# Hybrid GLA / pooling / memory-attention block: start-up order of the weight fold and memory norm, and moving the output-weight split into the first block

A Trainium2 kernel in raw Bass, reviewed for correctness before it was run.

## The reference

~~~python
import jax, jax.numpy as jnp
from jax import lax
import numpy as np
D_MODEL = 1024
BATCH = 1
SEQ = 4096
DEPTH = 1
N_MEM = 256
D_MIX = D_MODEL
D_GLA = D_MIX // 2
GLA_HEADS = 4
GLA_DK = (D_GLA // 2) // GLA_HEADS
GLA_DV = D_GLA // GLA_HEADS
GLA_RANK = 16
GLA_NORMALIZER = 16.0
CHUNK = 64
D_POOL = D_MIX // 4
POOL_WINDOWS = (2, 4, 8, 16)
POOL_GROUP = D_POOL // len(POOL_WINDOWS)
D_MEM = D_MIX - D_GLA - D_POOL
MEM_HEADS = 4
MEM_DH = D_MEM // MEM_HEADS
EPS = 1e-6
SPLIT_SIZES = (
    GLA_HEADS * GLA_DK,
    GLA_HEADS * GLA_DK,
    D_GLA,
    GLA_RANK,
    D_GLA,
    D_POOL,
    D_POOL,
    D_MEM,
    D_MEM,
)
D_IN = int(sum(SPLIT_SIZES))
SPLIT_IDX = [int(i) for i in np.cumsum(SPLIT_SIZES)[:-1]]
kernel_name = "hybrid_gla_pool_memxattn_block"
def rmsnorm(x, g):
    x32 = x.astype(jnp.float32)
    y = x32 * lax.rsqrt(jnp.mean(x32 * x32, axis=-1, keepdims=True) + EPS)
    return (y * g.astype(jnp.float32)).astype(x.dtype)
def gla_chunked(q, k, v, gk):
    B, T, H, dk = q.shape
    dv = v.shape[-1]
    n = T // CHUNK
    def to_chunks(a):
        return a.astype(jnp.float32).reshape(B, n, CHUNK, H, a.shape[-1]).transpose(0, 3, 1, 2, 4)
    q, k, v, gk = to_chunks(q) * (dk ** -0.5), to_chunks(k), to_chunks(v), to_chunks(gk)
    b = jnp.cumsum(gk, axis=3)
    q_d = q * jnp.exp(b)
    k_d = k * jnp.exp(-b)
    scores = jnp.einsum('bhnid,bhnjd->bhnij', q_d, k_d)
    tril = jnp.tril(jnp.ones((CHUNK, CHUNK), dtype=bool))
    scores = jnp.where(tril, scores, 0.0)
    o_intra = jnp.einsum('bhnij,bhnje->bhnie', scores, v)
    b_last = b[:, :, :, -1:, :]
    k_end = k * jnp.exp(b_last - b)
    chunk_state = jnp.einsum('bhncd,bhnce->bhnde', k_end, v)
    chunk_decay = jnp.exp(b_last[:, :, :, 0, :])
    def step(S, inp):
        dec, cs = inp
        return dec[..., None] * S + cs, S
    S0 = jnp.zeros((B, H, dk, dv), jnp.float32)
    _, S_prev = lax.scan(step, S0, (jnp.moveaxis(chunk_decay, 2, 0), jnp.moveaxis(chunk_state, 2, 0)))
    S_prev = jnp.moveaxis(S_prev, 0, 2)
    o_inter = jnp.einsum('bhncd,bhnde->bhnce', q_d, S_prev)
    o = o_intra + o_inter
    return o.transpose(0, 2, 3, 1, 4).reshape(B, T, H, dv)
def multiscale_pool(u):
    B, T, _ = u.shape
    u32 = u.astype(jnp.float32)
    cs = jnp.cumsum(u32, axis=1)
    W = max(POOL_WINDOWS)
    cs_pad = jnp.concatenate([jnp.zeros((B, W, D_POOL), jnp.float32), cs], axis=1)
    pos = jnp.arange(T)
    outs = []
    for g, w in enumerate(POOL_WINDOWS):
        lo, hi = g * POOL_GROUP, (g + 1) * POOL_GROUP
        c_now = cs[:, :, lo:hi]
        c_prev = cs_pad[:, W - w:W - w + T, lo:hi]
        count = jnp.minimum(pos + 1, w).astype(jnp.float32)[None, :, None]
        outs.append((c_now - c_prev) / count - u32[:, :, lo:hi])
    return jnp.stack(outs, axis=2)
def memory_attention(q_mem, mem_n, w_mem_kv):
    B, T, _ = q_mem.shape
    M = mem_n.shape[1]
    kv = mem_n @ w_mem_kv
    k_m, v_m = jnp.split(kv, 2, axis=-1)
    q = q_mem.reshape(B, T, MEM_HEADS, MEM_DH)
    k_m = k_m.reshape(B, M, MEM_HEADS, MEM_DH)
    v_m = v_m.reshape(B, M, MEM_HEADS, MEM_DH)
    s = jnp.einsum('bthd,bmhd->bhtm', q.astype(jnp.float32), k_m.astype(jnp.float32)) * (MEM_DH ** -0.5)
    p = jax.nn.softmax(s, axis=-1)
    o = jnp.einsum('bhtm,bmhd->bthd', p, v_m.astype(jnp.float32))
    return o.reshape(B, T, D_MEM)
def setup_inputs(seed: int = 0) -> dict:
    key = jax.random.key(seed)
    ks = jax.random.split(key, 14)
    f = jnp.float32
    return {
        "x": jax.random.normal(ks[0], (BATCH, SEQ, D_MODEL), f),
        "mem": jax.random.normal(ks[1], (BATCH, N_MEM, D_MODEL), f),
        "norm_g": 1.0 + 0.02 * jax.random.normal(ks[2], (D_MODEL,), f),
        "w_in": jax.random.normal(ks[3], (D_MODEL, D_IN), f) * D_MODEL ** -0.5,
        "w_gk_up": jax.random.normal(ks[4], (GLA_RANK, GLA_HEADS * GLA_DK), f) * GLA_RANK ** -0.5,
        "b_gk": 0.01 * jax.random.normal(ks[5], (GLA_HEADS * GLA_DK,), f),
        "gla_norm_g": 1.0 + 0.02 * jax.random.normal(ks[6], (GLA_DV,), f),
        "pool_w": jax.random.normal(ks[7], (len(POOL_WINDOWS), POOL_GROUP, POOL_GROUP), f) * POOL_GROUP ** -0.5,
        "pool_scale": 1.0 + 0.02 * jax.random.normal(ks[8], (D_POOL,), f),
        "mem_norm_g": 1.0 + 0.02 * jax.random.normal(ks[9], (D_MODEL,), f),
        "w_mem_kv": jax.random.normal(ks[10], (D_MODEL, 2 * D_MEM), f) * D_MODEL ** -0.5,
        "w_out": jax.random.normal(ks[11], (D_MIX, D_MODEL), f) * D_MIX ** -0.5,
        "final_g": 1.0 + 0.02 * jax.random.normal(ks[12], (D_MODEL,), f),
    }
def reference(x, mem, norm_g, w_in, w_gk_up, b_gk, gla_norm_g, pool_w, pool_scale,
              mem_norm_g, w_mem_kv, w_out, final_g):
    B, T, _ = x.shape
    dt = x.dtype
    mem_n = rmsnorm(mem, mem_norm_g)
    for _layer in range(DEPTH):
        h = rmsnorm(x, norm_g)
        proj = h @ w_in
        q_g, k_g, v_g, gk_lr, gate_g, u_p, gate_p, q_m, gate_m = jnp.split(proj, SPLIT_IDX, axis=-1)
        gk_logit = (gk_lr @ w_gk_up + b_gk).astype(jnp.float32)
        gk = jax.nn.log_sigmoid(gk_logit) / GLA_NORMALIZER
        o_gla = gla_chunked(q_g.reshape(B, T, GLA_HEADS, GLA_DK),
                            k_g.reshape(B, T, GLA_HEADS, GLA_DK),
                            v_g.reshape(B, T, GLA_HEADS, GLA_DV),
                            gk.reshape(B, T, GLA_HEADS, GLA_DK))
        o_gla = rmsnorm(o_gla, gla_norm_g).reshape(B, T, D_GLA)
        o_gla = (o_gla * jax.nn.silu(gate_g.astype(jnp.float32))).astype(dt)
        pooled = multiscale_pool(u_p)
        o_pool = jnp.einsum('btgp,gpq->btgq', pooled, pool_w.astype(jnp.float32)).reshape(B, T, D_POOL)
        o_pool = (o_pool * pool_scale.astype(jnp.float32) * jax.nn.silu(gate_p.astype(jnp.float32))).astype(dt)
        o_mem = memory_attention(q_m, mem_n, w_mem_kv)
        o_mem = (o_mem * jax.nn.silu(gate_m.astype(jnp.float32))).astype(dt)
        mixed = jnp.concatenate([o_gla, o_pool, o_mem], axis=-1)
        x = x + mixed @ w_out
    return rmsnorm(x, final_g)
_drawn_inputs = setup_inputs
def setup_inputs(seed=0):
    import zlib
    import numpy as np
    out = dict(_drawn_inputs(seed))
    spreads = {}
    factors = {'norm_g': 3.26,
     'b_gk': 52.401,
     'gla_norm_g': 194.51,
     'pool_scale': 110.64,
     'mem_norm_g': 63.144,
     'final_g': 24.219}
    for name, (base, spread) in spreads.items():
        noise = np.random.default_rng([zlib.crc32(name.encode()), seed]).standard_normal(out[name].shape)
        drawn = base * np.exp(spread * noise) if base else spread * noise
        out[name] = __import__('jax').numpy.asarray(drawn.astype(out[name].dtype))
    for name, factor in factors.items():
        out[name] = (out[name] * factor).astype(out[name].dtype)
    return out
~~~

## The kernel before

This version passed the check below.

Parts that the change does not touch are left out, as marked.

~~~python
from contextlib import ExitStack
import numpy as np
import concourse.bass as bass
from concourse import mybir
ALU = mybir.AluOpType
ACT = mybir.ActivationFunctionType
AX = mybir.AxisListType
F32 = mybir.dt.float32
F16 = mybir.dt.float16
I32 = mybir.dt.int32
BF16 = mybir.dt.bfloat16
RMAX = bass.bass_isa.ReduceOp.absmax
P = 128
D = 1024
KT = D // P
TB = 256
NT = TB // P
CHUNK = 64
NC = TB // CHUNK
HEADS = 4
DK = 64
DV = 128
RANK = 16
NPAIR = HEADS // 2
NMEM = 256
MT = NMEM // P
HALO = 16
EPS = 1e-6
NORMALIZER = 16.0
QSCALE = DK ** -0.5
MSCALE = 64 ** -0.5
CQ, CK, CV, CG, CU, CGP, CGM, CQM, CLR = 0, 256, 512, 1024, 1536, 1792, 2048, 2304, 2560
DIN = CLR + RANK
WIDE = CLR
TOP = 14
EXP_MASK = 0x7F800000
SCALE_FIELD = float((127 + TOP + 127) << 23)
INV_FIELD = float(-(TOP << 23))
TINY = 2.0 ** -100
XBITS = 10
MEM_AFTER = 5
EXP_LN = "natural_log_exp_and_others"
O_X, O_XN, O_MIX, O_T, O_U, O_QB = 0, 8192, 16384, 24576, 33024, 35200
O_KD, O_KE, O_V, O_WO, O_GATE = 39296, 41344, 43392, 47488, 80256
O_MHL, O_KAB, O_ST, O_S, O_Y, O_QM, O_END = 88448, 96640, 100736, 104832, 109952, 114048, 116096
O_TAIL = DIN * KT * 4
def hybrid_block(nc, xt, x, memt, w_in, w_ut, w_gk_up, vecs, pool_w, counts, w_mem, w_out, final_g, out):
    NB = xt.shape[0]
    ctx = ExitStack()
    with ctx:
        def sb(name, shape, dt):
            return ctx.enter_context(nc.sbuf_tensor(name, shape, dt))
        def sem(name):
            return ctx.enter_context(nc.semaphore(name))
# ... lines 55 to 119 left out
        S = view(O_S, [NC + 1, NPAIR, P], F32)
# ... lines 121 to 132 left out
        bank = [ctx.enter_context(nc.psum_tensor(f"bank{i}", [P, 512], F32)) for i in range(8)]
# ... lines 134 to 147 left out
        max_in, max_all, prep, hi_w, lo_w, hi_v, hi_o, lo_o, scaled = (
            sem(n) for n in ("max_in", "max_all", "prep", "hi_w", "lo_w", "hi_v", "hi_o", "lo_o", "scaled"))
        low_rank = sem("low_rank")
        pe_lr, pe_q, pe_k, pe_logit, pe_v, pe_p2, pe_out, pe_ket, pe_sc, pe_ms, pe_st, pe_rb, pe_pt, pe_o, pe_msq, pe_pv = (
# ... lines 152 to 170 left out
        def run_blocks(eng, step, tail):
            step(0, True, False)
            with eng.Fori(1, NB - 1) as i:
                step(i, False, False)
            step(NB - 1, False, True)
            tail(NB)
        @block.sync
        def _(sp):
            sp.dma_start(vec[:, 0:26], vecs).then_inc(d_vec, 16)
            sp.dma_start(cnt[:, :, :], counts).then_inc(d_vec, 16)
            sp.dma_start(up2[0:RANK, :], w_gk_up).then_inc(d_vec, 16)
            sp.dma_start(up2[RANK:2 * RANK, :], w_gk_up).then_inc(d_vec, 16)
            sp.dma_start(fg[:, :], final_g.partition_broadcast(P)).then_inc(d_vec, 16)
            sp.dma_start(memb, memt).then_inc(d_mem, 16)
            sp.dma_start(wmraw, w_mem).then_inc(d_mem, 16)
            sp.dma_start(wut, w_ut).then_inc(d_wut, 16)
            sp.wait_ge(cleared, 1)
            for g in range(4):
                h = g % 2
                sp.dma_start(pwb[64 * h:64 * h + 64, g // 2, 64 * h:64 * h + 64], pool_w[g]).then_inc(d_wut, 16)
            for k in range(KT):
                sp.dma_start(wraw[:, k, 0:CU], w_in[:, k, 0:CU]).then_inc(d_w[k], 16)
                sp.dma_start(wraw[:, k, CGP:DIN], w_in[:, k, CU:DIN - 256]).then_inc(d_w[k], 16)
            sp.wait_ge(memk_done, 1)
            sp.wait_ge(memv_done, 1)
            sp.dma_start(woraw, w_out).then_inc(d_wout, 16)
            wait_split(sp, 0)
            sp.dma_start(xb, xt[0]).then_inc(d_x, 16)
            def outputs(j, t):
                rows = bass.ds(j * TB + t * P, P)
                if isinstance(j, int) and j == 0 and t == 0:
                    sp.wait_ge(lo_o, KT)
                    sp.wait_ge(hi_o, KT)
                else:
                    sp.wait_ge(d_store, (j * NT + t) * 16)
# ... lines 206 to 209 left out
                if not last:
                    sp.wait_ge(x_hi, 2 * (i + 1))
                    sp.wait_ge(x_lo, 2 * (i + 1))
                    sp.dma_start(xb, xt[i + 1] if first else xt[bass.ds(i + 1, 1)].rearrange(
                        "a p k t -> (a p) k t")).then_inc(d_x, 16)
                if not first:
                    for t in range(NT):
                        outputs(i - 1, t)
            def tail(n):
                for t in range(NT):
                    outputs(n - 1, t)
                sp.wait_ge(d_store, 16 * NT * n)
            run_blocks(sp, step, tail)
        @block.tensor
        def _(pe):
            pe.wait_ge(built, 3)
            pe.wait_ge(mem_sum, 3)
            nc.tensor.matmul(bank[0][:, 0:NMEM], ones[:, :], msq[:, 0, :], start=True, stop=True).then_inc(mem_ms, 1)
            pe.wait_ge(d_wut, 16 * 5)
            for k in range(KT):
                for g in range(2):
                    mm = nc.tensor.matmul(bank[4 + k // 2][:, (k % 2) * 256 + g * P:(k % 2) * 256 + g * P + P],
                                          wut[:, g, k * P:(k + 1) * P], pwb[:, g, :], start=True, stop=True)
            mm.then_inc(fold_done, 1)
            pe.wait_ge(mem_n, KT)
            for j in range(2):
                for k in range(KT):
                    mm = nc.tensor.matmul(bank[1][:, j * NMEM:(j + 1) * NMEM], wmraw[:, k, j * P:(j + 1) * P],
                                          memb[:, k, :], start=k == 0, stop=k == KT - 1)
            mm.then_inc(memk_done, 1)
            for j in range(MT):
                for k in range(KT):
                    mm = nc.tensor.matmul(bank[2][:, j * 256:(j + 1) * 256], memb[:, k, j * P:(j + 1) * P],
                                          wmraw[:, k, 256:512], start=k == 0, stop=k == KT - 1)
            mm.then_inc(memv_done, 1)
            def rms_sum(n):
                pe.wait_ge(sq_add, 3 * (n + 1))
                nc.tensor.matmul(bank[3][:, 0:TB], ones[:, :], sq[:, 0, :], start=True, stop=True).then_inc(pe_rb, 1)
            pe.wait_ge(memk_out, 2)
            rms_sum(0)
            def split(ap, tiles, parts):
                last = (tiles - 1, 2)
                for k in range(tiles):
                    for n, (a, b) in enumerate(((0, 0), (0, 1), (1, 0))):
                        lhs, rhs = parts(k, a, b)
                        mm = nc.tensor.matmul(ap, lhs, rhs, start=k == 0 and n == 0, stop=(k, n) == last)
                return mm
            def features(b, c0):
# ... lines 258 to 262 left out
            def out_proj(j, n):
# ... lines 264 to 269 left out
                split(bank[h][:, :], KT, lambda k, p, r: (mhl[:, p, k, t * P:(t + 1) * P],
                                                          wo[:, r, k, h * 512:(h + 1) * 512])).then_inc(pe_out, 1)
            def bank_free(i, first, b):
                if first:
                    return
                pe.wait_ge(y_add, 4 * i - 1 + b)
            def step(i, first, last):
# ... lines 277 to 282 left out
                for r in range(2):
                    for k in range(KT):
                        mm = nc.tensor.matmul(bank[0][0:2 * RANK, 0:TB], wlr[:, k, :], xn[:, r, k, :],
                                              start=r == 0 and k == 0, stop=r == 1 and k == KT - 1)
                mm.then_inc(pe_lr, 1)
# ... lines 288 to 291 left out
                for j in range(2):
                    mm = nc.tensor.matmul(bank[3][:, j * TB:(j + 1) * TB], up2[:, j * P:(j + 1) * P],
                                          lrs[0:2 * RANK, :], start=True, stop=True)
                mm.then_inc(pe_logit, 1)
                if not first:
# ... lines 297 to 306 left out
                features(3, CG + 256).then_inc(pe_p2, 1)
                for n, c in enumerate((CU, CGP, CGM, CQM)):
                    if n < 2:
                        pe.wait_ge(v_out, 2 * i + n + 1)
# ... lines 311 to 316 left out
                else:
                    pe.wait_ge(fold_out, 4)
                for t in range(NT):
                    for p in range(NPAIR):
# ... lines 321 to 333 left out
                def mem_scores(n):
# ... lines 335 to 339 left out
                    nc.tensor.matmul(bank[b][:, :], qm[:, p, t * P:(t + 1) * P], kmt[:, p, :, :],
                                     start=True, stop=True).then_inc(pe_ms, 1)
                def state(c, b):
                    t, odd = c // 2, c % 2
# ... lines 344 to 357 left out
                def head_out(p, b):
                    for t in range(NT):
                        for h in range(2):
                            nc.tensor.matmul(bank[b][:, h * TB + t * P:h * TB + (t + 1) * P],
                                             v[:, t, (2 * p + h) * DV:(2 * p + h + 1) * DV],
                                             sT[:, t, 2 * p + h, :], start=t == 0 and h == 0, stop=False,
                                             skip_group_check=True)
                    o3 = bank[b][:, :].rearrange("p (h t) -> p h t", h=2)
                    for c in range(NC):
                        mm = nc.tensor.matmul(o3[:, :, c * CHUNK:(c + 1) * CHUNK], S[:, c, p, :],
                                              qb[:, p, :, c * CHUNK:(c + 1) * CHUNK], start=False,
                                              stop=c == NC - 1, skip_group_check=True)
                    mm.then_inc(pe_o, 1)
                def head_ms(p):
                    pe.wait_ge(o_sq, 2 * i + p + 1)
                    nc.tensor.matmul(bank[6 + p][:, :], ones[:, :], osq[p], start=True,
                                     stop=True).then_inc(pe_msq, 1)
                def quarter(n):
                    if not first:
# ... lines 377 to 411 left out
                for h in range(HEADS):
                    p, r0 = h // 2, 64 * (h % 2)
                    ps = bank[2][r0:r0 + 64, p * TB:(p + 1) * TB]
                    for m in range(MT):
                        for n, (a, b) in enumerate(((0, 0), (0, 1), (1, 0))):
                            mm = nc.tensor.matmul(ps, vm[:, a, m, h * 64:(h + 1) * 64],
                                                  pt[:, p, ((h % 2) * MT + m) * 2 + b, :],
                                                  start=m == 0 and n == 0, stop=m == MT - 1 and n == 2)
                mm.then_inc(pe_pv, 1)
                quarter(3)
                head_ms(0)
                head_ms(1)
            def tail(n):
                for b in range(4):
                    if b < 2:
                        bank_free(n, False, b)
                    out_proj(n - 1, b)
            run_blocks(pe, step, tail)
        @block.scalar
        def _(act):
            nc.scalar.preload_act_table_set(EXP_LN)
            act.wait_ge(d_mem, 32)
            nc.scalar.activation(msq, memb, ACT.Square).then_inc(mem_sq, 1)
            act.wait_ge(mem_ms, 1)
            act.wait_ge(built, 3)
            nc.scalar.activation(rmem, bank[0][:, 0:NMEM], ACT.Ln, bias=eps[:, 0:1], scale=1.0 / D).then_inc(mem_ln, 1)
            act.wait_ge(mem_ln, 1)
            nc.scalar.activation(rmem, rmem, ACT.Exp, scale=-0.5).then_inc(mem_r, 1)
            act.wait_ge(fold_done, 1)
            for n in range(4):
                nc.scalar.activation(wraw[:, 2 * n:2 * n + 2, CU:CU + 256],
                                     bank[4 + n][:, :].rearrange("p (a b) -> p a b", a=2), ACT.Copy).then_inc(fold_out, 1)
            act.wait_ge(memk_done, 1)
            act.wait_ge(cleared, 2)
            for h in range(2):
                r = slice(64 * h, 64 * h + 64)
                nc.scalar.activation(kmt[r, :, h, :], bank[1][r, :].rearrange("p (a b) -> p a b", a=2),
                                     ACT.Copy).then_inc(memk_out, 1)
            act.wait_ge(memv_done, 1)
            nc.scalar.activation(vraw, bank[2][:, :].rearrange("p (a b) -> p a b", a=MT), ACT.Copy).then_inc(memv_out, 1)
            act.wait_ge(scaled, 2)
            nc.scalar.activation(vm[:, 0, :, :], vraw, ACT.Copy, scale=s_v).then_inc(hi_v, 1)
            def hi_tile(k):
                if k == 4:
                    act.wait_ge(prep, 1)
                nc.scalar.activation(whl[:, 0, k, :], wraw[:, k, 0:WIDE], ACT.Copy, scale=gs[:, k:k + 1]).then_inc(hi_w, 1)
            def squares(n):
                act.wait_ge(d_x, 16 * (n + 1))
                nc.scalar.activation(sq, xb, ACT.Square).then_inc(x_sq, 1)
            def rstd(n):
                act.wait_ge(pe_rb, n + 1)
                nc.scalar.activation(sq[:, 1, :], bank[3][:, 0:TB], ACT.Ln, bias=eps[:, 0:1],
                                     scale=1.0 / D).then_inc(rb_ln, 1)
                act.wait_ge(rb_ln, n + 1)
                nc.scalar.activation(sq[:, 1, :], sq[:, 1, :], ACT.Exp, bias=eps[:, 1:2],
                                     scale=-0.5).then_inc(rb_ok, 1)
            def x_parts(n):
                act.wait_ge(xn_ok, n + 1)
                if not isinstance(n, int) or n:
                    act.wait_ge(pe_pv, n)
                for h in range(2):
                    k = slice(h * KT // 2, (h + 1) * KT // 2)
                    nc.scalar.activation(xn[:, 0, k, :], xb[:, k, :], ACT.Copy).then_inc(x_hi, 1)
            for k in range(5):
                hi_tile(k)
            wait_split(act, 2)
            act.wait_ge(low_rank, 3)
            squares(0)
            for k in range(5, KT):
                hi_tile(k)
            rstd(0)
            x_parts(0)
            act.wait_ge(scaled, 3)
            for k in range(KT):
                nc.scalar.activation(wo[:, 0, k, :], woraw[:, k, :], ACT.Copy, scale=g_out[:, k:k + 1]).then_inc(hi_o, 1)
            def mixed_hi(n):
                act.wait_ge(m_sc, n + 1)
                nc.scalar.activation(mhl[:, 0, :, :], mixed, ACT.Copy, scale=s_m).then_inc(m_hi, 1)
            def norm_y(j, t):
                act.wait_ge(y_add, 4 * (j + 1) + 2 * t + 2)
                act.wait_ge(pe_ms, 4 * (j + 1))
                nc.scalar.activation(junk, yb, ACT.Square, accum_out=ysum[:, 0:1]).then_inc(y_sq, 1)
                act.wait_ge(y_sq, 2 * j + t + 1)
                nc.scalar.activation(yr[:, 1:2], ysum[:, 0:1], ACT.Ln, bias=eps[:, 0:1],
                                     scale=1.0 / D).then_inc(y_ln, 1)
                act.wait_ge(y_ln, 2 * j + t + 1)
                nc.scalar.activation(yr[:, 0:1], yr[:, 1:2], ACT.Exp, scale=-0.5).then_inc(y_r, 1)
            def step(i, first, last):
                act.wait_ge(pe_lr, i + 1)
                if not first:
                    act.wait_ge(mix_g, 2 * i)
                nc.scalar.activation(lrs[0:2 * RANK, :], bank[0][0:2 * RANK, 0:TB], ACT.Copy,
                                     scale=sc_in[0:2 * RANK, :]).then_inc(lr_out, 1)
                act.wait_ge(z_ok, 2 * (i + 1))
                nc.scalar.activation(ta, tm, ACT.Abs).then_inc(abs_ok, 1)
                act.wait_ge(abs_ok, i + 1)
                nc.scalar.activation(ta, ta, ACT.Exp, scale=-1.0).then_inc(expabs, 1)
                act.wait_ge(expabs, i + 1)
                nc.scalar.activation(ta, ta, ACT.Ln, bias=1.0).then_inc(softplus, 1)
                act.wait_ge(b_ok, 2 * (i + 1))
                nc.scalar.activation(te, tb, ACT.Exp, scale=1.0 / NORMALIZER).then_inc(eb_ok, 1)
                nc.scalar.activation(ta, tb, ACT.Exp, scale=-1.0 / NORMALIZER).then_inc(enb_ok, 1)
                act.wait_ge(bl_ok, i + 1)
                nc.scalar.activation(tm, tm, ACT.Exp, scale=1.0 / NORMALIZER).then_inc(ebl_ok, 1)
                for t in range(NT):
                    act.wait_ge(pe_v, 2 * i + t + 1)
                    nc.scalar.activation(v[:, t, :], bank[t][:, :], ACT.Copy, scale=sc_in).then_inc(v_out, 1)
                    if t == 0 and not first:
                        mixed_hi(i - 1)
                if first:
                    act.wait_ge(lo_o, KT)
                    act.wait_ge(hi_o, KT)
                def silu(n, b, g):
                    act.wait_ge(pe_p2, 6 * i + n)
                    nc.scalar.activation(gate[:, g:g + 2, :], bank[b][:, :].rearrange("p (a t) -> p a t", a=2),
                                         ACT.Silu, scale=sc_in).then_inc(p2_out, 1)
                silu(1, 2, 0)
                silu(2, 3, 2)
                act.wait_ge(pe_p2, 6 * i + 3)
                act.wait_ge(halo_ok, i + 1)
                nc.scalar.activation(ub[:, :, HALO:], bank[0][:, :].rearrange("p (a t) -> p a t", a=2), ACT.Copy,
                                     scale=sc_in).then_inc(p2_out, 1)
                silu(4, 1, 4)
                silu(5, 2, 6)
                nc.scalar.preload_act_table_set(EXP_LN)
                act.wait_ge(pe_p2, 6 * i + 6)
                if not first:
                    act.wait_ge(y_sq, 2 * (i - 1))
                nc.scalar.activation(qm, bank[3][:, :].rearrange("p (a t) -> p a t", a=2), ACT.Copy,
                                     scale=sc_in).then_inc(p2_out, 1)
                if not last:
                    if not first:
# ... lines 544 to 546 left out
                if first:
                    act.wait_ge(cleared, 4)
                for odd in range(2):
                    r = slice(64 * odd, 64 * odd + 64)
                    nc.scalar.activation(kab[r, odd, :, :], bank[4][r, :].rearrange("p (a b) -> p a b", b=P),
                                         ACT.Copy).then_inc(ket_out, 1)
                def p_exp_of(n):
                    act.wait_ge(nmax_ok, 4 * i + n + 1)
# ... lines 555 to 560 left out
                    for h in range(2):
                        a = nc.scalar.activation(pr[n % 2][:, h, :], bank[2 + n % 2][:, h * 256:(h + 1) * 256], ACT.Exp,
                                                 bias=nm[:, 2 * n + h:2 * n + h + 1], scale=MSCALE,
                                                 accum_out=psum_p[:, 2 * n + h:2 * n + h + 1])
                    a.then_inc(p_exp, 1)
                def p_hi_of(n):
                    act.wait_ge(pn_ok, 4 * i + n + 1)
                    if n >= 2:
                        act.wait_ge(pe_pt, 4 * i + n - 1)
                    nc.scalar.activation(phl[n % 2][:, 0, :, :], pr[n % 2], ACT.Copy).then_inc(p_hi, 1)
                p_exp_of(0)
                p_exp_of(1)
# ... lines 573 to 588 left out
                for p in range(NPAIR):
                    act.wait_ge(pe_msq, 2 * i + p + 1)
                    nc.scalar.activation(osq[p], bank[6 + p][:, :].rearrange("p (a t) -> p a t", a=2), ACT.Ln,
                                         bias=eps[:, 0:1], scale=1.0 / DV).then_inc(o_ln, 1)
                    act.wait_ge(o_ln, 2 * i + p + 1)
                    nc.scalar.activation(osq[p], osq[p], ACT.Exp, scale=-0.5).then_inc(o_r, 1)
                if not first:
                    norm_y(i - 1, 1)
            def tail(n):
                mixed_hi(n - 1)
                norm_y(n - 1, 0)
                norm_y(n - 1, 1)
            run_blocks(act, step, tail)
        @block.vector
        def _(dve):
            nc.vector.memset(pwb, 0.0).then_inc(cleared, 1)
            nc.vector.memset(kmt[:, :, :, :], 0.0).then_inc(cleared, 1)
            nc.vector.memset(keep[:, :], 1.0).then_inc(gk_ok, 1)
            dve.wait_ge(gk_ok, 1)
            nc.vector.memset(keep[:, 0:TB:CHUNK], 0.0).then_inc(gk_ok, 1)
            dve.wait_ge(d_vec, 16 * 5)
            dve.wait_ge(mem_r, 1)
            for k in range(KT):
                nc.vector.scalar_tensor_tensor(memb[:, k, :], memb[:, k, :], g_mem[:, k:k + 1], rmem,
                                               ALU.mult, ALU.mult).then_inc(mem_n, 1)
            steps = [0]
            def after(ins):
                steps[0] += 1
                ins.then_inc(max_in, 1)
                dve.wait_ge(max_in, steps[0])
            def exponents(src, s, inv):
                after(nc.vector.tensor_scalar(m_tmp, src, TINY, None, ALU.max))
                after(nc.vector.tensor_scalar(e_tmp.bitcast(I32), m_tmp.bitcast(I32), EXP_MASK, None, ALU.bitwise_and))
                nc.vector.tensor_scalar(s.bitcast(I32), e_tmp.bitcast(I32), -1.0, SCALE_FIELD, ALU.mult, ALU.add)
                after(nc.vector.tensor_scalar(inv.bitcast(I32), e_tmp.bitcast(I32), INV_FIELD, None, ALU.add))
            def normalise(n):
                dve.wait_ge(rb_ok, n + 1)
                r = sq[:, 1:2, :].broadcast_to([P, KT, TB])
                nc.vector.tensor_tensor(xb, xb, r, ALU.mult).then_inc(xn_ok, 1)
            dve.wait_ge(fold_out, 4)
            for k in range(KT):
                dve.wait_ge(d_w[k], 32)
                a = nc.vector.tensor_reduce(wmx[:, 0, k:k + 1], wraw[:, k, :], AX.X, ALU.max, apply_absolute_value=True)
                if k == MEM_AFTER:
                    dve.wait_ge(memv_out, 1)
                    after(nc.vector.tensor_reduce(mmax[:, 0:1], vraw, AX.XY, ALU.max, apply_absolute_value=True))
                    nc.vector.tensor_copy(mmax[:, 1:2], mmax[:, 0:1]).then_inc(mmax_ok, 1)
                if k == MEM_AFTER + 1:
                    dve.wait_ge(max_all, 1)
                    exponents(mmax[:, 2:3], s_v, i_v)
                    nc.vector.tensor_copy(mmax[:, 3:4], mmax[:, 2:3]).then_inc(scaled, 1)
            after(a)
            after(nc.vector.tensor_tensor(wmx[:, 0, :], wmx[:, 0, :], g_in, ALU.mult))
            nc.vector.tensor_reduce(mmax[:, 1:2], wmx[:, 0, :], AX.X, ALU.max,
                                    apply_absolute_value=True).then_inc(mmax_ok, 1)
            dve.wait_ge(max_all, 2)
            exponents(mmax[:, 2:3], s_w, i_w)
            nc.vector.tensor_scalar(sc_q, i_w, 2.0 ** -XBITS * QSCALE, None, ALU.mult)
            nc.vector.tensor_scalar(sc_in, i_w, 2.0 ** -XBITS, None, ALU.mult)
            nc.vector.tensor_scalar(gs, g_in, s_w, None, ALU.mult).then_inc(scaled, 1)
            dve.wait_ge(hi_v, 1)
            nc.vector.scalar_tensor_tensor(vm[:, 1, :, :], vraw, s_v, vm[:, 0, :, :], ALU.mult,
                                           ALU.subtract).then_inc(prep, 1)
            dve.wait_ge(scaled, 2)
            for k in range(KT):
                dve.wait_ge(hi_w, k + 1)
                nc.vector.scalar_tensor_tensor(whl[:, 1, k, :], wraw[:, k, 0:WIDE], gs[:, k:k + 1],
                                               whl[:, 0, k, :], ALU.mult, ALU.subtract).then_inc(lo_w, 1)
                if k == KT - 2:
                    normalise(0)
            dve.wait_ge(d_wout, 16)
            for k in range(KT):
                a = nc.vector.tensor_reduce(wmx[:, 1, k:k + 1], woraw[:, k, :], AX.X, ALU.max, apply_absolute_value=True)
            after(a)
            after(nc.vector.tensor_tensor(wmx[:, 1, :], wmx[:, 1, :], g_out, ALU.mult))
            nc.vector.tensor_reduce(mmax[:, 1:2], wmx[:, 1, :], AX.X, ALU.max,
                                    apply_absolute_value=True).then_inc(mmax_ok, 1)
            dve.wait_ge(max_all, 3)
            exponents(mmax[:, 2:3], s_o, i_o)
            after(nc.vector.tensor_scalar(g_out, g_out, s_o, None, ALU.mult))
            nc.vector.tensor_copy(mmax[:, 3:4], mmax[:, 2:3]).then_inc(scaled, 1)
            for k in range(KT):
                dve.wait_ge(hi_o, k + 1)
                nc.vector.scalar_tensor_tensor(wo[:, 1, k, :], woraw[:, k, :], g_out[:, k:k + 1], wo[:, 0, k, :],
                                               ALU.mult, ALU.subtract).then_inc(lo_o, 1)
            def mixed_lo(n):
                dve.wait_ge(m_all, n + 1)
                nc.vector.tensor_scalar(m_tmp, mmax[:, 2:3], TINY, None, ALU.max).then_inc(m_tiny, 1)
                dve.wait_ge(m_tiny, n + 1)
                nc.vector.tensor_scalar(e_tmp.bitcast(I32), m_tmp.bitcast(I32), EXP_MASK, None,
                                        ALU.bitwise_and).then_inc(m_exp, 1)
                dve.wait_ge(m_exp, n + 1)
                nc.vector.tensor_scalar(i_m.bitcast(I32), e_tmp.bitcast(I32), INV_FIELD, None,
                                        ALU.add).then_inc(m_inv, 1)
                nc.vector.tensor_scalar(s_m.bitcast(I32), e_tmp.bitcast(I32), -1.0, SCALE_FIELD, ALU.mult,
                                        ALU.add).then_inc(m_sc, 1)
                dve.wait_ge(m_inv, n + 1)
                nc.vector.tensor_scalar(sc_out, i_m, i_o, None, ALU.mult).then_inc(sc_ok, 1)
                dve.wait_ge(m_hi, n + 1)
                nc.vector.scalar_tensor_tensor(mhl[:, 1, :, :], mixed, s_m, mhl[:, 0, :, :], ALU.mult,
                                               ALU.subtract).then_inc(m_lo, 1)
            def add_rows(j, n):
                t, h = n // 2, n % 2
# ... lines 692 to 704 left out
            def step(i, first, last):
# ... lines 706 to 712 left out
                dve.wait_ge(z_ok, 2 * (i + 1))
                dve.wait_ge(softplus, i + 1)
                nc.vector.scalar_tensor_tensor(tm, tm, 0.0, ta, ALU.min, ALU.subtract).then_inc(gk_ok, 1)
                dve.wait_ge(gk_ok, i + 3)
                for j in range(2):
                    nc.vector.tensor_tensor_scan(tb[:, j, :], keep[:, :], tm[:, j, :], 0.0, ALU.mult,
                                                 ALU.add).then_inc(b_ok, 1)
                dve.wait_ge(b_ok, 2 * (i + 1))
                b4 = tb.rearrange("p a (c t) -> p (a c) t", t=CHUNK)
                nc.vector.tensor_tensor(tm.rearrange("p a (c t) -> p (a c) t", t=CHUNK),
                                        b4[:, :, CHUNK - 1:CHUNK].broadcast_to([P, 2 * NC, CHUNK]), b4,
                                        ALU.subtract).then_inc(bl_ok, 1)
                dve.wait_ge(eb_ok, i + 1)
                dve.wait_ge(pe_q, i + 1)
                if first:
                    dve.wait_ge(cleared, 5)
                else:
                    dve.wait_ge(pe_o, 2 * i)
                for h in range(2):
                    r = slice(64 * h, 64 * h + 64)
                    nc.vector.scalar_tensor_tensor(qb[r, :, h, :], bank[1][r, :].rearrange("p (a t) -> p a t", a=2),
                                                   sc_q[r, :], te[r, :, :], ALU.mult, ALU.mult).then_inc(q_ok, 1)
                nc.vector.tensor_copy(dec[:, :, :], te[:, :, CHUNK - 1:TB:CHUNK]).then_inc(dec_ok, 1)
                dve.wait_ge(enb_ok, i + 1)
                dve.wait_ge(pe_k, i + 1)
                if not first:
                    dve.wait_ge(pe_msq, 2 * i)
                k3 = bank[2][:, :].rearrange("p (a t) -> p a t", a=2)
                nc.vector.scalar_tensor_tensor(kd, k3, sc_in, ta, ALU.mult, ALU.mult).then_inc(kd_ok, 1)
                dve.wait_ge(ebl_ok, i + 1)
                nc.vector.scalar_tensor_tensor(ke, k3, sc_in, tm, ALU.mult, ALU.mult).then_inc(ke_ok, 1)
                if not first:
                    mixed_lo(i - 1)
                for w, (r, a, s) in enumerate(((0, 0, s2), (64, 0, s4), (0, 1, s2), (64, 1, s4))):
                    dve.wait_ge(w_sum, 4 * (i + 1))
                    dve.wait_ge(halo_ok, i + 2)
                    rr = slice(r, r + 64)
                    inv = 1.0 / (2, 4, 8, 16)[w]
                    if not first:
                        nc.vector.scalar_tensor_tensor(ub[rr, a, HALO:], s[rr, a, HALO:], inv, ub[rr, a, HALO:],
                                                       ALU.mult, ALU.subtract).then_inc(pooled, 1)
                    else:
                        nc.vector.tensor_tensor(s[rr, a, HALO:2 * HALO], s[rr, a, HALO:2 * HALO], cnt[rr, a, :],
                                                ALU.mult).then_inc(cut, 1)
                        nc.vector.scalar_tensor_tensor(ub[rr, a, 2 * HALO:], s[rr, a, 2 * HALO:], inv,
                                                       ub[rr, a, 2 * HALO:], ALU.mult, ALU.subtract)
                        dve.wait_ge(cut, w + 1)
                        nc.vector.tensor_tensor(ub[rr, a, HALO:2 * HALO], s[rr, a, HALO:2 * HALO],
                                                ub[rr, a, HALO:2 * HALO], ALU.subtract).then_inc(pooled, 1)
                mask = causal[:, :].bitcast(I32).unsqueeze(1).broadcast_to([P, 4, P])
                def masked(t):
                    if first:
                        dve.wait_ge(built, 3)
                        dve.wait_ge(cleared, 5)
                    dve.wait_ge(pe_sc, 2 * i + t + 1)
                    nc.vector.memset(idle[:, t:t + 1], 0.0)
# ... lines 769 to 777 left out
                def p_norm(n):
                    dve.wait_ge(p_exp, 4 * i + n + 1)
                    nc.vector.reciprocal(rsum[:, 2 * n:2 * n + 2], psum_p[:, 2 * n:2 * n + 2]).then_inc(rs_ok, 1)
                    dve.wait_ge(rs_ok, 4 * i + n + 1)
                    r = rsum[:, 2 * n:2 * n + 2].unsqueeze(2).broadcast_to([P, 2, NMEM])
                    nc.vector.tensor_tensor(pr[n % 2], pr[n % 2], r, ALU.mult).then_inc(pn_ok, 1)
                def state(c, b):
# ... lines 785 to 850 left out
                nc.vector.tensor_reduce(mmax[:, 1:2], mixed, AX.XY, ALU.max,
                                        apply_absolute_value=True).then_inc(mmax_ok, 1)
                if not first:
                    norm_rows(i - 1, 1)
# ... lines 855 to 863 left out
        def _(pool):
            nc.gpsimd.memset(ones[:, :], 1.0).then_inc(built, 1)
            nc.gpsimd.memset(eps[:, 0:1], EPS)
            nc.gpsimd.memset(eps[:, 1:2], float(np.log(2.0 ** XBITS)))
# ... lines 868 to 874 left out
            pool.wait_ge(ident_ok, 4)
            nc.gpsimd.memset(causal[0:64, 64:128], 0.0).then_inc(built, 1)
            nc.gpsimd.tensor_copy(ident16[:, :], ident[:, :]).then_inc(built, 1)
            def fold_rows(buf, n0, signal):
                for n, half in enumerate((4, 2, 1)):
# ... lines 880 to 883 left out
            def x_lo_of(n):
                for h in range(2):
                    k = slice(h * KT // 2, (h + 1) * KT // 2)
                    pool.wait_ge(x_hi, 2 * n + h + 1)
                    nc.gpsimd.tensor_tensor(xn[:, 1, k, :], xb[:, k, :], xn[:, 0, k, :],
                                            ALU.subtract).then_inc(x_lo, 1)
            pool.wait_ge(mem_sq, 1)
            fold_rows(msq, 0, mem_sum)
            for n in range(3):
                pool.wait_ge(mmax_ok, n + 1)
                nc.gpsimd.partition_all_reduce(mmax[:, 2:3], mmax[:, 1:2], P, RMAX).then_inc(max_all, 1)
                if n == 1:
                    pool.wait_ge(scaled, 2)
                    lr = wraw[:, :, CLR:DIN]
                    nc.gpsimd.tensor_tensor(lr, lr, gs.unsqueeze(2).broadcast_to([P, KT, RANK]),
# ... lines 899 to 901 left out
                    pool.wait_ge(low_rank, 2)
                    nc.gpsimd.tensor_tensor(wlr[:, :, RANK:], lr, wlr[:, :, 0:RANK], ALU.subtract).then_inc(low_rank, 1)
                    pool.wait_ge(x_sq, 1)
                    fold_rows(sq, 0, sq_add)
                    x_lo_of(0)
            wait_split(pool, KT - 1)
            nc.gpsimd.memset(ub[:, :, 0:HALO], 0.0).then_inc(halo_ok, 1)
            nc.gpsimd.memset(qb, 0.0).then_inc(cleared, 1)
            pool.wait_ge(hi_o, KT)
            pool.wait_ge(lo_o, KT)
            nc.gpsimd.memset(kab, 0.0).then_inc(cleared, 1)
            nc.gpsimd.memset(sT, 0.0).then_inc(cleared, 1)
            nc.gpsimd.memset(S[:, 0, :, :], 0.0).then_inc(s_carry, 1)
            def p_lo_of(i, n):
                pool.wait_ge(p_hi, 4 * i + n + 1)
                nc.gpsimd.tensor_tensor(phl[n % 2][:, 1, :, :], pr[n % 2], phl[n % 2][:, 0, :, :],
                                        ALU.subtract).then_inc(p_lo, 1)
            def step(i, first, last):
                L = HALO + TB
# ... lines 921 to 945 left out
def kernel(**inputs):
# ... lines 947 to 949 left out
    T = a["x"].shape[1]
# ... lines 951 to 978 left out
    args = [nc.dram_tensor(f"in_{n}", x.shape, mybir.dt.from_np(x.dtype), kind="ExternalInput").ap()
            for n, x in arrays.items()]
    out = nc.dram_tensor("out", (T, D), F32, kind="ExternalOutput").ap()
# ... lines 982 to 985 left out
~~~

## The change

The change shortens the start-up of the kernel. The tensor engine folds the pooling weights before it sums the memory squares. The scalar engine evacuates the fold early, and the vector engine reduces the first weight tile before it normalises the memory. The fp16 high/low split of `w_out`, which is not needed until the first output projection, moves from the preamble into block 0 behind the GLA gate work. The query step now waits only for its own buffer to be cleared.

~~~diff
--- before.py
+++ after.py
@@ -221,17 +221,17 @@
                 sp.wait_ge(d_store, 16 * NT * n)
             run_blocks(sp, step, tail)
         @block.tensor
         def _(pe):
-            pe.wait_ge(built, 3)
-            pe.wait_ge(mem_sum, 3)
-            nc.tensor.matmul(bank[0][:, 0:NMEM], ones[:, :], msq[:, 0, :], start=True, stop=True).then_inc(mem_ms, 1)
             pe.wait_ge(d_wut, 16 * 5)
             for k in range(KT):
                 for g in range(2):
                     mm = nc.tensor.matmul(bank[4 + k // 2][:, (k % 2) * 256 + g * P:(k % 2) * 256 + g * P + P],
                                           wut[:, g, k * P:(k + 1) * P], pwb[:, g, :], start=True, stop=True)
             mm.then_inc(fold_done, 1)
+            pe.wait_ge(built, 3)
+            pe.wait_ge(mem_sum, 3)
+            nc.tensor.matmul(bank[0][:, 0:NMEM], ones[:, :], msq[:, 0, :], start=True, stop=True).then_inc(mem_ms, 1)
             pe.wait_ge(mem_n, KT)
             for j in range(2):
                 for k in range(KT):
                     mm = nc.tensor.matmul(bank[1][:, j * NMEM:(j + 1) * NMEM], wmraw[:, k, j * P:(j + 1) * P],
@@ -431,17 +431,17 @@
         def _(act):
             nc.scalar.preload_act_table_set(EXP_LN)
             act.wait_ge(d_mem, 32)
             nc.scalar.activation(msq, memb, ACT.Square).then_inc(mem_sq, 1)
+            act.wait_ge(fold_done, 1)
+            for n in range(4):
+                nc.scalar.activation(wraw[:, 2 * n:2 * n + 2, CU:CU + 256],
+                                     bank[4 + n][:, :].rearrange("p (a b) -> p a b", a=2), ACT.Copy).then_inc(fold_out, 1)
             act.wait_ge(mem_ms, 1)
             act.wait_ge(built, 3)
             nc.scalar.activation(rmem, bank[0][:, 0:NMEM], ACT.Ln, bias=eps[:, 0:1], scale=1.0 / D).then_inc(mem_ln, 1)
             act.wait_ge(mem_ln, 1)
             nc.scalar.activation(rmem, rmem, ACT.Exp, scale=-0.5).then_inc(mem_r, 1)
-            act.wait_ge(fold_done, 1)
-            for n in range(4):
-                nc.scalar.activation(wraw[:, 2 * n:2 * n + 2, CU:CU + 256],
-                                     bank[4 + n][:, :].rearrange("p (a b) -> p a b", a=2), ACT.Copy).then_inc(fold_out, 1)
             act.wait_ge(memk_done, 1)
             act.wait_ge(cleared, 2)
             for h in range(2):
                 r = slice(64 * h, 64 * h + 64)
@@ -480,11 +480,8 @@
             for k in range(5, KT):
                 hi_tile(k)
             rstd(0)
             x_parts(0)
-            act.wait_ge(scaled, 3)
-            for k in range(KT):
-                nc.scalar.activation(wo[:, 0, k, :], woraw[:, k, :], ACT.Copy, scale=g_out[:, k:k + 1]).then_inc(hi_o, 1)
             def mixed_hi(n):
                 act.wait_ge(m_sc, n + 1)
                 nc.scalar.activation(mhl[:, 0, :, :], mixed, ACT.Copy, scale=s_m).then_inc(m_hi, 1)
             def norm_y(j, t):
@@ -512,8 +509,13 @@
                 nc.scalar.activation(te, tb, ACT.Exp, scale=1.0 / NORMALIZER).then_inc(eb_ok, 1)
                 nc.scalar.activation(ta, tb, ACT.Exp, scale=-1.0 / NORMALIZER).then_inc(enb_ok, 1)
                 act.wait_ge(bl_ok, i + 1)
                 nc.scalar.activation(tm, tm, ACT.Exp, scale=1.0 / NORMALIZER).then_inc(ebl_ok, 1)
+                if first:
+                    act.wait_ge(scaled, 3)
+                    for k in range(KT):
+                        nc.scalar.activation(wo[:, 0, k, :], woraw[:, k, :], ACT.Copy,
+                                             scale=g_out[:, k:k + 1]).then_inc(hi_o, 1)
                 for t in range(NT):
                     act.wait_ge(pe_v, 2 * i + t + 1)
                     nc.scalar.activation(v[:, t, :], bank[t][:, :], ACT.Copy, scale=sc_in).then_inc(v_out, 1)
                     if t == 0 and not first:
@@ -605,13 +607,8 @@
             nc.vector.memset(kmt[:, :, :, :], 0.0).then_inc(cleared, 1)
             nc.vector.memset(keep[:, :], 1.0).then_inc(gk_ok, 1)
             dve.wait_ge(gk_ok, 1)
             nc.vector.memset(keep[:, 0:TB:CHUNK], 0.0).then_inc(gk_ok, 1)
-            dve.wait_ge(d_vec, 16 * 5)
-            dve.wait_ge(mem_r, 1)
-            for k in range(KT):
-                nc.vector.scalar_tensor_tensor(memb[:, k, :], memb[:, k, :], g_mem[:, k:k + 1], rmem,
-                                               ALU.mult, ALU.mult).then_inc(mem_n, 1)
             steps = [0]
             def after(ins):
                 steps[0] += 1
                 ins.then_inc(max_in, 1)
@@ -624,10 +621,16 @@
             def normalise(n):
                 dve.wait_ge(rb_ok, n + 1)
                 r = sq[:, 1:2, :].broadcast_to([P, KT, TB])
                 nc.vector.tensor_tensor(xb, xb, r, ALU.mult).then_inc(xn_ok, 1)
+            dve.wait_ge(d_vec, 16 * 5)
             dve.wait_ge(fold_out, 4)
             for k in range(KT):
+                if k == 1:
+                    dve.wait_ge(mem_r, 1)
+                    for m in range(KT):
+                        nc.vector.scalar_tensor_tensor(memb[:, m, :], memb[:, m, :], g_mem[:, m:m + 1], rmem,
+                                                       ALU.mult, ALU.mult).then_inc(mem_n, 1)
                 dve.wait_ge(d_w[k], 32)
                 a = nc.vector.tensor_reduce(wmx[:, 0, k:k + 1], wraw[:, k, :], AX.X, ALU.max, apply_absolute_value=True)
                 if k == MEM_AFTER:
                     dve.wait_ge(memv_out, 1)
@@ -666,12 +669,8 @@
             dve.wait_ge(max_all, 3)
             exponents(mmax[:, 2:3], s_o, i_o)
             after(nc.vector.tensor_scalar(g_out, g_out, s_o, None, ALU.mult))
             nc.vector.tensor_copy(mmax[:, 3:4], mmax[:, 2:3]).then_inc(scaled, 1)
-            for k in range(KT):
-                dve.wait_ge(hi_o, k + 1)
-                nc.vector.scalar_tensor_tensor(wo[:, 1, k, :], woraw[:, k, :], g_out[:, k:k + 1], wo[:, 0, k, :],
-                                               ALU.mult, ALU.subtract).then_inc(lo_o, 1)
             def mixed_lo(n):
                 dve.wait_ge(m_all, n + 1)
                 nc.vector.tensor_scalar(m_tmp, mmax[:, 2:3], TINY, None, ALU.max).then_inc(m_tiny, 1)
                 dve.wait_ge(m_tiny, n + 1)
@@ -724,9 +723,9 @@
                                         ALU.subtract).then_inc(bl_ok, 1)
                 dve.wait_ge(eb_ok, i + 1)
                 dve.wait_ge(pe_q, i + 1)
                 if first:
-                    dve.wait_ge(cleared, 5)
+                    dve.wait_ge(cleared, 3)
                 else:
                     dve.wait_ge(pe_o, 2 * i)
                 for h in range(2):
                     r = slice(64 * h, 64 * h + 64)
@@ -740,8 +739,13 @@
                 k3 = bank[2][:, :].rearrange("p (a t) -> p a t", a=2)
                 nc.vector.scalar_tensor_tensor(kd, k3, sc_in, ta, ALU.mult, ALU.mult).then_inc(kd_ok, 1)
                 dve.wait_ge(ebl_ok, i + 1)
                 nc.vector.scalar_tensor_tensor(ke, k3, sc_in, tm, ALU.mult, ALU.mult).then_inc(ke_ok, 1)
+                if first:
+                    for k in range(KT):
+                        dve.wait_ge(hi_o, k + 1)
+                        nc.vector.scalar_tensor_tensor(wo[:, 1, k, :], woraw[:, k, :], g_out[:, k:k + 1],
+                                                       wo[:, 0, k, :], ALU.mult, ALU.subtract).then_inc(lo_o, 1)
                 if not first:
                     mixed_lo(i - 1)
                 for w, (r, a, s) in enumerate(((0, 0, s2), (64, 0, s4), (0, 1, s2), (64, 1, s4))):
                     dve.wait_ge(w_sum, 4 * (i + 1))
~~~

## The check

The check is the build for the chip, then a run in the instruction-level simulator with its race detector on. The run must end, and the outputs must be finite and agree with the reference within bounds. The ways it can end:

A. it passes
B. a data race: two accesses to the same memory (SBUF, PSUM or DRAM) that nothing orders, a PSUM bank conflict among them
C. a semaphore race: a wait that different increments can meet, or an increment or clear that is not ordered with a wait and can change what the wait sees
D. deadlock or hang: instructions wait on each other for ever, whether the build finds the cycle, the simulator stops, or the run times out
E. NaN or inf turns up in an output or on the way
F. wrong values: finite, but they differ from the reference by more than the check allows
G. a read of memory that was never written or still holds another tile's data, or an access out of bounds
H. the build refuses the kernel: no space, an operand or instruction that the hardware rules do not allow, or a check of the builder such as low-precision accumulation
I. the chip stops the program with an error

## The review, before the run

**Fold before memory sum.**
- On PE the fold waits `pe.wait_ge(d_wut, 16 * 5)`, which is `wut` plus four `pwb` loads. Those loads sit behind `sp.wait_ge(cleared, 1)`, the first DVE memset. Nothing there depends on `mem_ms`, so no cycle forms.
- The fold writes banks 4–7 and the memory sum writes bank 0, so ACT evacuating the fold does not share a bank with the sum.
- The fold copies fill columns `CU:CU+256` of `wraw`. The `w_in` loads skip exactly those columns.
- The later `built, 3` wait still precedes use of `ones` and `eps`.

**Memory norm inside the reduce loop.**
- DVE now waits `d_vec`, `fold_out` 4 and `d_w[0]`, then `mem_r` at `k == 1`. ACT signals `fold_out` before `mem_r`, and both need only PE, Pool and the loads.
- `mem_n` still reaches 8 before `memv_out` is required at `k == MEM_AFTER` (5).
- SP issues every `d_w` load before it blocks on `memk_done`. The inner loop uses `m`, so `k` and `a` survive.

**Deadlock around `hi_o` / `lo_o`.** Pool stops at `pool.wait_ge(hi_o, KT)` before clearing `kab`, `sT` and `S[:, 0]`, so nothing ahead of the split may need those clears.
- `cleared` counts DVE 2, `qb` 3, `kab` 4, `sT` 5. The query wait at 5 would now hang; at 3 it names the `qb` memset, which Pool issues before its `hi_o` wait.
- Increments 4 and 5 come only after `lo_o`, which follows the wait at 3, so that wait is unambiguous.
- ACT reaches the split after `ebl_ok`; `scaled` 3 is in DVE's preamble. DVE reaches `lo_o` after `ke`, and the ACT signals it waits for on the way in block 0, `softplus`, `eb_ok`, `enb_ok` and `ebl_ok`, precede `hi_o` on ACT.
- ACT's `v_out` needs `pe_v`, which should need at most `lr_out` and `q_ok`; both come before the split. `halo_ok` 1 is also ahead of Pool's wait.
- `cleared` 4 on ACT and 5 in `masked` come after the split.

**`woraw` lives longer.** If it starts at `O_TAIL` = 82432, its 32768 bytes end at 115200. That covers most of `gate`, all of `mhl`, `kab`, `sT`, `S` and the `O_Y` slot, and part of `qm`.
- Silu and `qm` follow ACT's `lo_o`/`hi_o` waits, and Pool's memsets follow its own.
- The y load in the dynamic loop does not take the `isinstance(j, int)` branch, and its `d_store` wait is 0 for the first load of block 0. It does follow `x_hi` ≥ 4. ACT issues `x_parts(1)` after `pe_pv`, so after the `lo_o` wait, and the load is ordered.
- DVE writes in block 0 before `lo_o` (`tm`, `tb`, `qb`, `kd`, `ke`) end at 43392.

**`wo` over `wraw`.** `wo` spans 47488–80256, `wraw` tiles 4–7. ACT writes after `scaled` 3, so every `lo_w` is done, and after `low_rank` 3. PE reads `wo` only for an output projection, whose `mixed` split comes later on both engines.

**Least trusted place.** ACT used to pass `scaled` 3 before writing `lrs`; now it writes `lrs` first. The guard `mix_g` suggests `lrs` shares storage, perhaps with `gate` at 80256, inside `wraw` tile 7. `xn_ok` is raised after `lo_w` 7 of 8, so ACT's own waits do not cover the last read. Ordering then rests on `pe_lr`. It holds if PE waits for the full weight split before the low-rank matmuls. Those lines are not shown, but the feature matmuls right after need that split too. If `lrs` lies below tile 7, there is no conflict.

**Numerics and shapes.** The arithmetic is unchanged. `g_out`, `s_o` and `woraw` are stable until their last use.

A 83%, B 7%, C 2%, D 4%, E 1%, F 1%, G 1%, H 1%, I 0%.

Forecast: A

## The result

The version passed the check.

## An earlier try

An earlier version of this change deadlocked:

~~~text
DeadlockException: Deadlock detected!
simulate(): machine quiescent with 49 timeline(s) still parked — deadlock:
  core 0 I-100: parked on SemWait { wait: SyncWait { sync_type: semaphore, id: 174, ant_name: Some("x_hi"), wait_mode: sem_ge_reg, wait_value: None, wait_reg: Some("SP_tmp_97") }, receive_overhead_ns: 0 }
  core 0 I-2417: parked on SemWait { wait: SyncWait { sync_type: semaphore, id: 144, ant_name: Some("pe_v"), wait_mode: sem_ge_imm, wait_value: Some(2), wait_reg: None }, receive_overhead_ns: 8 }
  core 0 I-2420: parked on DeviceAcquire { device: Engine { engine: Activation, component: WAIT_STAGE }, role: OTHER, parts: DeviceParts { mask: 65535, mode: 0 } }
  core 0 I-2877: parked on SemWait { wait: SyncWait { sync_type: semaphore, id: 115, ant_name: Some("cleared"), wait_mode: sem_ge_imm, wait_value: Some(5), wait_reg: None }, receive_overhead_ns: 7 }
  core 0 I-2878: parked on DeviceAcquire { device: Engine { engine: DVE, component: WAIT_STAGE }, role: OTHER, parts: DeviceParts { mask: 65535, mode: 0 } }
  core 0 I-2879: parked on DeviceAcquire { device: Engine { engine: DVE, component: WAIT_STAGE }, role: OTHER, parts: DeviceParts { mask: 65535, mode: 0 } }
[cut]
~~~

From that version to this one:

~~~diff
--- before.py
+++ after.py
@@ -718,19 +718,19 @@
                                                  ALU.add).then_inc(b_ok, 1)
                 dve.wait_ge(b_ok, 2 * (i + 1))
                 b4 = tb.rearrange("p a (c t) -> p (a c) t", t=CHUNK)
                 nc.vector.tensor_tensor(tm.rearrange("p a (c t) -> p (a c) t", t=CHUNK),
                                         b4[:, :, CHUNK - 1:CHUNK].broadcast_to([P, 2 * NC, CHUNK]), b4,
                                         ALU.subtract).then_inc(bl_ok, 1)
                 dve.wait_ge(eb_ok, i + 1)
                 dve.wait_ge(pe_q, i + 1)
                 if first:
-                    dve.wait_ge(cleared, 5)
+                    dve.wait_ge(cleared, 3)
                 else:
                     dve.wait_ge(pe_o, 2 * i)
                 for h in range(2):
                     r = slice(64 * h, 64 * h + 64)
                     nc.vector.scalar_tensor_tensor(qb[r, :, h, :], bank[1][r, :].rearrange("p (a t) -> p a t", a=2),
                                                    sc_q[r, :], te[r, :, :], ALU.mult, ALU.mult).then_inc(q_ok, 1)
                 nc.vector.tensor_copy(dec[:, :, :], te[:, :, CHUNK - 1:TB:CHUNK]).then_inc(dec_ok, 1)
                 dve.wait_ge(enb_ok, i + 1)
                 dve.wait_ge(pe_k, i + 1)
~~~

## Which parts matter

Each of these was run through the same check:

- the change without its part at lines 225 to 227 (from `pe.wait_ge(built, 3)`) of the kernel before: failed with a data race ("PsumBankConflict: PSUM bank conflict (core 0): Activation READ(bank0) and the earlier PE WRITE(bank0) both use PSUM bank 0, partitions 0-31, and nothing orders them: the earlier instruction is PE instruction #18 and engine Activation is only synchronized with PE instructions through #17. Two engines may not access one 2048-byte PSUM bank within the same 32-partition quadrant at the same time, reads included and whether or not their bytes overlap (here partitions 0-127 on PE and 0-127 on Activation): the bank is one single-ported RAM per partition and the")
- the change without its part at lines 234 to 435 (from `pe.wait_ge(mem_n, KT)`) of the kernel before: deadlocked ("DeadlockException: Deadlock detected! / simulate(): machine quiescent with 53 timeline(s) still parked — deadlock: /   core 0 I-177: parked on DeviceAcquire { device: Engine { engine: PE, component: WAIT_STAGE }, role: OTHER, parts: DeviceParts { mask: 65535, mode: 0 } }")
- the change without its part at lines 516 to 613 (from `for t in range(NT):`) of the kernel before: failed with a data race ("RaceCondition: Single-core race (core 0) / READ(arena) without proper synchronization with prior op WRITE(arena) which is DVE instruction #5, but this READ is only synchronized with DVE instructions through #3. / Prior Instruction I-2752 : DVE TensorScalarPtr wait:S[mem_r]>=1 out=[dt.float32@arena_set+20608:[[29024, 128], [1, 256]]] in=[dt.float32@arena_set+20608:[[29024, 128], [1, 256]], dt.float32@vec_set+8:[[32, 128], [1, 1]], dt.float32@whl_set+4608:[[20480, 128], [1, 256]]] op0=AluOpType.mult reverse0=False op1=AluOpType.mult reverse1=False apply_tr")

## Why

**The moved clear wait: an earlier try decides it.**
- On DVE, code order in block 0 is the query wait, the `qb` writes, `kd`, `ke`, then the loop that raises `lo_o`.
- On Pool, code order is the `qb` memset (`cleared` 3), `pool.wait_ge(hi_o, KT)`, `pool.wait_ge(lo_o, KT)`, then the `kab` and `sT` memsets (`cleared` 4 and 5).
- With 5 in the query wait, DVE stopped before `lo_o` and Pool stopped before the clears that DVE wanted. The earlier try printed `cleared` with `wait_value: Some(5)` and hung. Its only difference from this version is 5 against 3.
- In that hang ACT was parked on `pe_v` at 2, and its split stands before that wait, so `hi_o` was already 8. The missing count was `lo_o`. That `pe_v` 2 needs `q_ok` fits bank 1 holding both q and the second v tile, but that PE wait is left out above.
- Three is exact: two DVE memsets and `qb`. Increments 4 and 5 cannot come before `lo_o`. A wait of 2 would let the `qb` memset race the query (not run).

**Memory sum and bank 0.**
- The sum must run once. With the old copy kept at the front and the new one also present, its first copy raises `mem_ms` to 1. PE instructions then count 1 + 16 fold matmuls + 1 = 18.
- ACT was synchronised only through #17, the last fold matmul, and the tool named a conflict on bank 0 with #18. In this version the only `mem_ms` increment belongs to the matmul ACT reads.
- The fold uses banks 4 to 7, and PE's `pe.wait_ge(memk_out, 2)` follows ACT's read of bank 0.

**Memory norm inside the reduce loop.**
- Leaving out the part from `for t in range(NT):` kept the old normalise beside the new one and dropped ACT's split. It failed first on the doubled normalise: the race names DVE instruction #5, the first old `memb` write after four memsets, with DVE synchronised only through #3.
- That message places `memb` at arena element 20608, byte 82432, which is `O_TAIL`, and `rmem` inside `whl`.
- The late `rmem` reads stay ahead of ACT's `whl` writes: `act.wait_ge(scaled, 2)` stands before `hi_tile`, and DVE raises `scaled` 2 after the normalise.
- `w_out` is loaded only after `memk_done` and `memv_done`, and PE raises both after `pe.wait_ge(mem_n, KT)`.

**The fold's evacuation.** Without the part from `pe.wait_ge(mem_n, KT)`, neither the new memory sum nor the new fold copies exist, so nothing raises `mem_ms` or `fold_out`. That run deadlocked.

**The split in block 0.**
- ACT writes `wo` after `scaled` 3, which DVE raises after every `lo_w`. DVE's `lo_o` waits `hi_o` tile by tile.
- Before gates are written, ACT still has `act.wait_ge(lo_o, KT)`. Pool has the same guard before `kab`, `sT` and `S`.

**Not settled.**
- The three left-out runs double or delete work, so none tests the old order of a single part.
- Where `lrs` and `woraw` lie, and which line orders the first `lrs` write after the last weight reads, is not shown. The pass says only that something orders it or that the two do not overlap.
- No timing is shown, so the shorter start-up is unproven.

## On a chip

The pass leaves open whether the start-up is shorter on a chip, since no timing is shown. The Trainium skill's page "ScalarE: Activation LUTs" reports measured exp error of up to 165 ULP, and no hardware run is shown here.

## The review in hindsight

The forecast was right. The step that decided it was counting `cleared` by engine and by code order: "DVE 2, `qb` 3, `kab` 4, `sT` 5. The query wait at 5 would now hang". The earlier try hung in just that way, and the change from 5 to 3 is all that separates it from this version. The review also saw that 3 could be met only by the three intended increments.

Its remaining doubt, the first `lrs` write no longer behind `scaled` 3, was a fair one, because the ordering lines are left out; the pass shows no race there. One omission: it checked the waits around the moved memory norm without asking where `rmem` lives. The tool text later placed it inside `whl`, which ACT overwrites, and `act.wait_ge(scaled, 2)` is one line that closes this.

## What to carry to other kernels

When work moves from a preamble into the first trip, list every wait that now stands before it, and check that none needs an event released only after the moved work. Here a clear count of 5 hung and 3 passed. If such a wait is lowered, count who raises each step, check that the lower count cannot be met without the increment that guards the buffer, and check that whatever else the old count ordered still has a wait of its own. When a block is moved, confirm that the old copy is gone and the new one exists: doubled copies raced, and missing producers deadlocked.
